# A change to a kernel

A Trainium2 kernel in Tile. Each change is traced through the code before it is run; then its result is given, and at the end why.

## The inputs

From the reference program:

~~~python
D_MODEL = 1024
BATCH = 1
SEQ = 512
DEPTH = 2
DEC_BATCH = 8
DEC_SEQ = 1
PAST_LEN = 4096
PAGE_SIZE = 128
N_MIXERS = 2
N_HGRN = (DEPTH + 1) // 2
N_POOL = DEPTH // 2
HGRN_EXPAND = 128
HGRN_HEADS = D_MODEL // HGRN_EXPAND
HGRN_DK = HGRN_EXPAND
HGRN_DV = D_MODEL // HGRN_HEADS
HGRN_KTOT = HGRN_HEADS * HGRN_DK
HGRN_VTOT = HGRN_HEADS * HGRN_DV
HGRN_CHUNK = 32
POOL_WINDOWS = (2, 4, 8, 16)
POOL_GROUPS = len(POOL_WINDOWS)
POOL_GW = D_MODEL // POOL_GROUPS
POOL_HIST = max(POOL_WINDOWS) - 1
D_FF = 4 * D_MODEL
EPS = 1e-6
kernel_name = "hgrn2_pool_interleaved_decode_step"
_drawn_inputs = setup_inputs
def setup_inputs(seed: int = 0) -> dict:
    key = jax.random.key(seed)
    ks = jax.random.split(key, 20)
    nrm = lambda k, shape, s: jax.random.normal(k, shape, jnp.float32) * s
    gain = lambda k, shape: 1.0 + nrm(k, shape, 0.05)
    return {
        "x_prompt": nrm(ks[0], (BATCH, SEQ, D_MODEL), 1.0),
        "x_sample": nrm(ks[1], (DEC_BATCH, DEC_SEQ, D_MODEL), 1.0),
        "state_hgrn": nrm(ks[2], (N_HGRN, DEC_BATCH, HGRN_HEADS, HGRN_DK, HGRN_DV), 0.5),
        "state_pool": nrm(ks[3], (N_POOL, DEC_BATCH, POOL_HIST, D_MODEL), 1.0),
        "hgrn_norm": gain(ks[4], (N_HGRN, D_MODEL)),
        "hgrn_w_in": nrm(ks[5], (N_HGRN, D_MODEL, 2 * HGRN_KTOT + 2 * HGRN_VTOT), D_MODEL ** -0.5),
        "hgrn_lb": nrm(ks[6], (N_HGRN + 1, HGRN_KTOT), 0.1),
        "hgrn_onorm": gain(ks[7], (N_HGRN, HGRN_VTOT)),
        "hgrn_w_out": nrm(ks[8], (N_HGRN, HGRN_VTOT, D_MODEL), HGRN_VTOT ** -0.5),
        "pool_norm": gain(ks[9], (N_POOL, D_MODEL)),
        "pool_w": nrm(ks[10], (N_POOL, POOL_GROUPS, POOL_GW, POOL_GW), POOL_GW ** -0.5),
        "pool_scale": gain(ks[11], (N_POOL, D_MODEL)),
        "mlp_norm": gain(ks[12], (DEPTH, D_MODEL)),
        "mlp_up": nrm(ks[13], (DEPTH, D_MODEL, D_FF), D_MODEL ** -0.5),
        "mlp_down": nrm(ks[14], (DEPTH, D_FF, D_MODEL), D_FF ** -0.5),
        "final_norm": gain(ks[15], (D_MODEL,)),
    }
def setup_inputs(seed=0):
    import zlib
    import numpy as np
    out = dict(_drawn_inputs(seed))
    spreads = {}
    factors = {}
    for name, (base, spread) in spreads.items():
        noise = np.random.default_rng([zlib.crc32(name.encode()), seed]).standard_normal(out[name].shape)
        drawn = base * np.exp(spread * noise) if base else spread * noise
        out[name] = __import__('jax').numpy.asarray(drawn.astype(out[name].dtype))
    for name, factor in factors.items():
        out[name] = (out[name] * factor).astype(out[name].dtype)
    return out
~~~

## The kernel

This version passes the check below.

~~~python
from contextlib import ExitStack
import numpy as np
import concourse.bass as bass
import concourse.tile as tile
from concourse import mybir
F32 = mybir.dt.float32
F32R = mybir.dt.float32r
U8 = mybir.dt.uint8
AF = mybir.ActivationFunctionType
ALU = mybir.AluOpType
PSUM = bass.MemoryType.PSUM
P = 128
D = 1024
NT = D // P
L = 512
NB = 8
T = L + NB
HT = T // 2
H = 8
NJ = L // P
NS = NB + 1
FF = 4096
NF = FF // P
G = 8
GATED = 5
AGAIN = 3
SOON = 3
SUMS = 2
SLOTS = 24
EXTRA = 2
DEPTH = 2
FIRST_STEPS = (5, 2, 1, 1, 2, 3, 2, 2)
STEPS, LAST_STEPS = (4, 2, 1, 1, 2, 2, 3, 2), (3, 2, 2, 1, 1, 1, 2, 1)
SAMPLE, LAST_SAMPLE = (6, 3, 4, 1, 1), (5, 2, 3, 0, 1)
STATE = (7, 4)
EARLY = 2
WARM = 14
HIST = 15
EPS = 1e-6
QS = float(P) ** -0.5
WINS = (2, 4, 8, 16)
V_HN, V_LB0, V_LB1, V_ON, V_PN, V_PS, V_M0, V_M1, V_FN = (8 * i for i in range(9))
K_ID = 0
K_INV = K_ID + P
K_END = K_INV + 4 * 16
LEVELS = (1, 4, 16)
M_LEV = {b: 384 * i for i, b in enumerate(LEVELS)}
M_END = 384 * 3
def _constants():
    n = np.zeros((P, K_END), np.float32)
    n[:, K_ID:K_ID + P] = np.eye(P)
    for i, w in enumerate(WINS):
        n[:, K_INV + 16 * i:K_INV + 16 * i + 16] = 1.0 / np.minimum(w, np.arange(16) + 1)
    m = np.zeros((P, M_END), np.float32)
    s = np.arange(P)
    for b in LEVELS:
        blk = P // (4 * b)
        one = np.zeros((P, blk, 6, b), np.float32)
        for k in range(blk):
            for i, run in enumerate((0, 1, 2, 0, 1, 0)):
                one[(s // (4 * b) == k) & (s // b % 4 == run), k, i, :] = 1
        one = one.reshape(P, 192)
        m[:, M_LEV[b]:M_LEV[b] + 384] = np.concatenate([one, one], 1)
    return n, m
def _order():
    mlp0 = 4 * H + NT
    n = 2 * G * (NF // G)
    pool = mlp0 + n
    mlp1 = pool + 2
    down = pool - NT
    out = [(i, False) for i in range(down + 2)]
    out += [(pool + c, None) for c in range(2)]
    out += [(i, False) for i in range(down + 2, pool)]
    out += [(i, True) for i in range(down, down + AGAIN)]
    out += [(mlp1 + m, m > 2) for m in range(G)]
    out += [(mlp1 + G + m, True) for m in range(SOON)]
    out += [(mlp1 + m, m % 2 == 0) for m in range(G)]
    out += [(i, False) for i in range(mlp1 + G + SOON, mlp1 + n)]
    return out
class _Mix:
    def __init__(self):
        self.now = 0
        self.sides = []
        self.running = False
    def spawn(self, steps, delay=0):
        self.sides.append([self.now + delay, steps])
        if not self.running:
            self._run()
    def tick(self):
        self.now += 1
        self._run()
    def _run(self):
        self.running = True
        for side in list(self.sides):
            while side[0] <= self.now:
                try:
                    side[0] = self.now + next(side[1])
                except StopIteration:
                    self.sides.remove(side)
                    break
        self.running = False
    def drain(self):
        while self.sides:
            self.tick()
def _kernel(ctx, tc, wall, xT, vec, kst, msk, s0, hist, y_o, sp_o, ss_o, pp_o, ps_o):
    nc = tc.nc
    ctx.enter_context(tc.manual_schedule(engines={mybir.EngineType.PE}))
    cp = ctx.enter_context(tc.tile_pool(name="const", bufs=1))
    rp = ctx.enter_context(tc.tile_pool(name="raw", bufs=3))
    sp = ctx.enter_context(tc.tile_pool(name="slots", bufs=SLOTS))
    pa = ctx.enter_context(tc.tile_pool(name="pa", bufs=2, space=PSUM))
    pr = ctx.enter_context(tc.tile_pool(name="pr", bufs=4, space=PSUM))
    mix = _Mix()
    taken = [0]
    extra = []
    lent = []
    def slot(shape, name):
        if extra and name in ("wh", "wl"):
            lent.append(extra.pop()(shape, F32R, name="wx", bufs=EXTRA))
            return lent[-1]
        taken[0] += 1
        assert taken[0] <= SLOTS, (name, taken)
        return sp.tile(shape, F32R, name=name, tag="s", bufs=SLOTS)
    def give(n):
        taken[0] -= n
    def free(w):
        for t in w:
            i = next((i for i, e in enumerate(lent) if e is t), None)
            if i is None:
                give(1)
            else:
                lent.pop(i)
                extra.append(mp.tile)
    def pair(name):
        t = slot([P, 2, T], name)
        return t[:, 0, :], t[:, 1, :]
    order = _order()
    raw, ahead, halved = [], [], [0]
    depth = [DEPTH]
    def load():
        if order:
            i, engine = order.pop(0)
            w = rp.tile([P, NT, P], F32, name="w")
            nc.sync.dma_start(w, wall[i].rearrange("p (k m) -> p k m", m=P))
            raw.append((w, engine))
    pool_w = []
    def split():
        w, engine = raw.pop(0)
        if engine is None:
            wh, wl = (pp.tile([P, NT, P], F32R, name=n, bufs=2) for n in ("poolwh", "poolwl"))
        else:
            wh, wl = slot([P, NT, P], "wh"), slot([P, NT, P], "wl")
        ks = slice(0, NT // 2), slice(NT // 2, NT)
        def low(wait):
            for k in ks:
                yield wait
                (nc.gpsimd if engine else nc.vector).tensor_tensor(wl[:, k], w[:, k], wh[:, k], op=ALU.subtract)
            halved[0] -= 1
        halved[0] += 1
        for k in ks:
            nc.scalar.copy(wh[:, k], w[:, k])
        mix.spawn(low(1 if mix.now > 16 and not engine and mix.now < 230 else 0))
        (pool_w if engine is None else ahead).append((wh, wl))
    def top_up():
        while raw and len(ahead) < depth[0] and taken[0] + 2 <= SLOTS + len(extra):
            split()
        while order and len(raw) < 2 and len(raw) + halved[0] < 3:
            load()
    def weights():
        while not ahead:
            split()
        got = ahead.pop(0)
        top_up()
        return got
    def tick():
        top_up()
        mix.tick()
    vt = cp.tile([P, 72], F32, name="vt")
    kt = cp.tile([P, K_END], F32, name="kt")
    x = cp.tile([P, NT, T], F32, name="x")
    ident = kt[:, K_ID:K_ID + P]
    nc.sync.dma_start(vt, vec)
    load()
    for i in range(NT):
        nc.sync.dma_start(x[:, i, :], xT[:, i, :])
    load()
    mean_w = cp.tile([P, P], F32, name="mean_w")
    nc.vector.memset(mean_w, 1.0 / D)
    head_w = cp.tile([P, P], F32, name="head_w")
    nc.vector.memset(head_w, 1.0 / P)
    eps_t = cp.tile([P, 1], F32, name="eps_t")
    nc.vector.memset(eps_t, EPS)
    lb = cp.tile([P, 8], F32, name="lb")
    lb1 = cp.tile([P, 8], F32, name="lb1")
    nlb1 = cp.tile([P, 8], F32, name="nlb1")
    lmax = cp.tile([P, 8], F32, name="lmax")
    le = cp.tile([P, 2, 8], F32, name="le")
    lsum = cp.tile([P, 8], F32, name="lsum")
    nc.vector.tensor_tensor(lmax, vt[:, V_LB0:V_LB0 + 8], vt[:, V_LB1:V_LB1 + 8], op=ALU.max)
    for i in range(2):
        nc.vector.tensor_tensor(le[:, i, :], vt[:, V_LB0 + 8 * i:V_LB0 + 8 * i + 8], lmax, op=ALU.subtract)
    nc.scalar.activation(le, le, AF.Exp)
    nc.scalar.activation(lmax[:, 0:1], eps_t, AF.Sqrt)
    nc.vector.tensor_tensor(lsum, le[:, 0, :], le[:, 1, :], op=ALU.add)
    nc.vector.reciprocal(lsum, lsum)
    nc.vector.tensor_tensor(lb, le[:, 0, :], lsum, op=ALU.mult)
    nc.vector.tensor_scalar(lb1, lb, -1.0, 1.0, op0=ALU.mult, op1=ALU.add)
    nc.vector.tensor_scalar(nlb1, lb1, -1.0, None, op0=ALU.mult)
    split()
    def halves(t):
        return t.rearrange("p (h n) -> p h n", h=2)
    def span(h):
        return slice(0, T) if h is None else slice(h * HT, (h + 1) * HT)
    def wide(t, h):
        return halves(t) if h is None else t[:, span(h)]
    def mm3(out, lhs, rhs, first, last):
        for n, (a, b) in enumerate(((0, 0), (0, 1), (1, 0))):
            for o, r in zip(out, rhs):
                nc.tensor.matmul(o, lhs[a], r[b], start=first and n == 0, stop=last and n == 2)
    def product(w, u, h=None):
        if h is None:
            acc = pa.tile([P, 2, 512], F32, name="acc")
            out, hs, step = [acc[:, 0, :HT], acc[:, 1, :HT]], (0, 1), 2
        else:
            acc = pr.tile([P, 512], F32, name="pr")
            out, hs, step = [acc[:, :HT]], (h,), 4
        for k in range(NT):
            mm3(out, [p[:, k, :] for p in w], [[p[:, span(i)] for p in u[k]] for i in hs], k == 0, k == NT - 1)
            if (k + 1) % step == 0:
                tick()
        return acc[:, :, :HT] if h is None else acc[:, :HT]
    def use(u, h=None):
        w = weights()
        acc = product(w, u, h)
        free(w)
        return acc
    def split_norm(u, i, g, h=None):
        gc = vt[:, g + i:g + i + 1]
        s = span(h)
        nc.scalar.activation(u[0][:, s], x[:, i, s], AF.Identity, scale=gc)
        nc.vector.scalar_tensor_tensor(u[1][:, s], x[:, i, s], gc, u[0][:, s], op0=ALU.mult, op1=ALU.subtract)
    def squares(state, pool, i, h=None, add_engine=None, apart=False):
        s = span(h)
        if "sum" not in state:
            state["sum"] = pool.tile([P, T], F32, name="sqs", bufs=SUMS)
            state["begun"] = set()
        new = not state["begun"] & ({h, None} if h is not None else {0, 1, None})
        state["begun"].add(h)
        sq = state["sum"] if new else pool.tile([P, T], F32, name="sq", bufs=2)
        nc.scalar.activation(sq[:, s], x[:, i, s], AF.Square)
        if apart:
            state["last"] = sq
        elif not new:
            (add_engine or nc.vector).tensor_tensor(state["sum"][:, s], state["sum"][:, s], sq[:, s], op=ALU.add)
    def rstd(r, state, pool, hs=(0, 1)):
        for h in hs:
            s = span(h)
            ps = pr.tile([P, 512], F32, name="pr")
            last = state.pop("last", None)
            nc.tensor.matmul(ps[:, :HT], mean_w, state["sum"][:, s], start=True, stop=last is None)
            if last is not None:
                nc.tensor.matmul(ps[:, :HT], mean_w, last[:, s], start=False, stop=True)
            t = pool.tile([P, HT], F32, name="Y" if pool is hp else "rs", bufs=5 if pool is hp else 2)
            nc.scalar.activation(t, ps[:, :HT], AF.Sqrt, bias=eps_t)
            nc.vector.reciprocal(r[:, s], t)
        yield 0
    hctx = ExitStack()
    hp = hctx.enter_context(tc.tile_pool(name="h", bufs=1))
    warm = hp.tile([P, NJ, P], F32, name="oT")[:, 0, :]
    nc.gpsimd.memset(warm, 0.0)
    ps = pr.tile([P, 512], F32, name="pr")
    for i in range(WARM):
        nc.tensor.matmul(ps[:, :P], warm, warm, start=True, stop=True)
    held = ExitStack()
    held.enter_context(tc.manual_schedule(engines={mybir.EngineType.PE, mybir.EngineType.DVE}))
    uin, parts = [], []
    with tc.manual_schedule(engines={mybir.EngineType.Activation}):
        for i in range(NT):
            uin.append(pair("u"))
            split_norm(uin[i], i, V_HN)
        split()
        for i, (n, b) in enumerate((("og", 1), ("z", 2), ("z", 2), ("sg", 2), ("sg", 2), ("f", 1), ("k", 1), ("gs", 1))):
            t = hp.tile([P, T], F32, name=n, bufs=b)
            parts.append(t)
            if i % 4 == 3:
                nc.vector.tensor_tensor(t, x[:, i, :], x[:, i, :], op=ALU.mult)
            else:
                nc.scalar.activation(t, x[:, i, :], AF.Square)
            if i % 2:
                nc.vector.tensor_tensor(t, t, parts[i - 1], op=ALU.add)
    load()
    mt = hp.tile([P, M_END], U8, name="mt")
    nc.sync.dma_start(kt, kst)
    for c in range(0, M_END, 384):
        mf = hp.tile([P, 384], F32, name="W", bufs=2)
        nc.sync.dma_start(mf, msk[:, c:c + 384])
        nc.gpsimd.tensor_copy(mt[:, c:c + 384], mf)
    v8 = cp.tile([P, H, NB], F32, name="v8")
    osm, gs8, og8, sq8 = (hp.tile([P, H, NS], F32, name=n) for n in ("osm", "gs8", "og8", "sq8"))
    A = hp.tile([P, NJ, P], F32, name="A")
    nc.gpsimd.memset(A, 0.0)
    half_w = hp.tile([P, NJ], F32, name="half_w")
    nc.gpsimd.memset(half_w, -0.5)
    ones = hp.tile([P, 1], F32, name="ones")
    nc.gpsimd.memset(ones, 1.0)
    on = [None] * H
    normed, came, whole = [], [], set()
    r1 = hp.tile([P, T], F32, name="r1")
    first = []
    def project():
        acc = first.pop(0) if first else [use(uin)]
        z = hp.tile([P, T], F32, name="z", bufs=2)
        for h, a in zip((None,) if len(acc) == 1 else (0, 1), acc):
            nc.vector.tensor_tensor(wide(z, h), a, wide(r1, h), op=ALU.mult)
        return z
    def gate_key(h, c):
        fz = early_z.pop(0) if early_z else project()
        sg = hp.tile([P, T], F32, name="sg", bufs=2)
        nc.scalar.activation(sg, fz, AF.Sigmoid)
        f = hp.tile([P, T], F32, name="f")
        nc.vector.tensor_scalar(f, sg, lb1[:, h:h + 1], lb[:, h:h + 1], op0=ALU.mult, op1=ALU.add)
        k = hp.tile([P, T], F32, name="k")
        nc.scalar.activation(k, sg, AF.Identity, scale=nlb1[:, h:h + 1], bias=lb1[:, h:h + 1])
        c.update(f=f, k=k, Y=[k], R=[f])
    def decay_keys(c):
        for b in LEVELS:
            n = L // b
            R = c["R"][-1]
            R2 = hp.tile([P, n // 2], F32, name=f"R{2 * b}")
            R4 = hp.tile([P, n // 4], F32, name=f"R{4 * b}", bufs=2)
            Y2 = hp.tile([P, L], F32, name="Y", bufs=5)
            nc.vector.tensor_tensor(R2, R[:, 0:n:2], R[:, 1:n:2], op=ALU.mult)
            decay(Y2, c["Y"][-1], R, b, 0)
            decay(Y2, Y2, R2, 2 * b, 0)
            nc.vector.tensor_tensor(R4, R2[:, 0::2], R2[:, 1::2], op=ALU.mult)
            c["Y"].append(Y2)
            c["R"].append(R4)
            yield 1
        R = c["R"][-1]
        Y2 = hp.tile([P, L], F32, name="Y", bufs=5)
        decay(Y2, c["Y"][-1], R, 64, 0)
        c["Y"].append(Y2)
        c["R128"] = hp.tile([P, NJ], F32, name="R128", bufs=2)
        nc.vector.tensor_tensor(c["R128"], R[:, 0::2], R[:, 1::2], op=ALU.mult)
    def runs(t, b, s=2):
        return t[:, :L].rearrange("p (k s b) -> p k s b", s=s, b=b)
    def times(out, a, R):
        nc.vector.tensor_tensor(out, a, R.unsqueeze(len(out.shape) - 1).broadcast_to(out.shape), op=ALU.mult)
    def decay(out, X, R, b, side):
        a, o = runs(X, b), runs(out, b)
        times(o[:, :, side, :], a[:, :, side, :], R[:, 1 - side:L // b:2])
        if X is not out:
            nc.scalar.copy(o[:, :, 1 - side, :], a[:, :, 1 - side, :])
    def query(c):
        qz = early_z.pop(0) if early_z else project()
        qg = hp.tile([P, T], F32, name="sg", bufs=2)
        nc.scalar.activation(qg, qz, AF.Sigmoid)
        q = c["q"] = hp.tile([P, 1 + T], F32, name="q", bufs=2)
        nc.gpsimd.memset(q[:, 0:1], 0.0)
        nc.vector.scalar_tensor_tensor(q[:, 1:], qz, QS, qg, op0=ALU.mult, op1=ALU.mult)
        c["X"], c["W"] = [q], []
        moving(c, 0)
    def moving(c, lev):
        b = LEVELS[lev]
        n = L // b
        R = c["R"][lev][:, :n].rearrange("p (k s) -> p k s", s=4)
        X = runs(c["X"][-1], b, 4)
        W = hp.tile([P, n // 4, 6, b], F32, name="W", bufs=2)
        X4 = hp.tile([P, L], F32, name="X", bufs=4)
        Xo = runs(X4, b, 4)
        nc.scalar.copy(W[:, :, 0:3, :], X[:, :, 1:4, :])
        times(W[:, :, 4, :], X[:, :, 3, :], R[:, :, 2])
        times(W[:, :, 3::2, :], W[:, :, 1::3, :], R[:, :, 1:2].broadcast_to([P, n // 4, 2]))
        nc.scalar.copy(Xo[:, :, 0, :], X[:, :, 0, :])
        times(Xo[:, :, 1, :], X[:, :, 1, :], R[:, :, 0])
        times(Xo[:, :, 2:4, :], W[:, :, 3::2, :], R[:, :, 0:1].broadcast_to([P, n // 4, 2]))
        c["X"].append(X4)
        c["W"].append(W)
    def level(c, lev):
        b = LEVELS[lev]
        Y = c["Y"][lev]
        Wf = c["W"][lev].rearrange("p k s b -> p (k s b)")
        Av = A.rearrange("p j (k s b) -> p (j k) s b", s=4, b=b)
        kk = L // b // 8
        mv = mt[:, M_LEV[b]:M_LEV[b] + 384].rearrange("p (k s b) -> p k s b", s=6, b=b)
        for jj in range(2):
            ps = pr.tile([P, 512], F32, name="pr")
            for j in range(2):
                t0 = jj * 2 + j
                nc.tensor.matmul(ps[:, j * 192:(j + 1) * 192], Y[:, t0 * P:(t0 + 1) * P], Wf[:, t0 * 192:(t0 + 1) * 192], start=True, stop=True)
            pv = ps[:, :384].rearrange("p (k s b) -> p k s b", s=6, b=b)
            s = 0
            for d in range(1, 4):
                n = 4 - d
                nc.vector.copy_predicated(
                    Av[:, jj * kk:(jj + 1) * kk, d:4, :].rearrange("p k s b -> p k (s b)"),
                    mv[:, :, s:s + n, :].rearrange("p k s b -> p k (s b)"),
                    pv[:, :, s:s + n, :].rearrange("p k s b -> p k (s b)"))
                s += n
    outs, gates = {}, {}
    def recurrence(h, c):
        d = FIRST_STEPS if h == 0 else STEPS if h < H - 1 else LAST_STEPS
        yield 1
        moving(c, 1)
        yield d[0] - 1
        level(c, 0)
        moving(c, 2)
        X128 = hp.tile([P, L], F32, name="X", bufs=4)
        decay(X128, c["X"][-1], c["R"][-1], 64, 1)
        yield d[1]
        level(c, 1)
        yield d[2]
        level(c, 2)
        yield d[3]
        v = c["v"]
        vps = pr.tile([P, NJ, P], F32, name="pr")
        for j in range(NJ):
            nc.tensor.transpose(vps[:, j, :], v[:, j * P:(j + 1) * P], ident)
        vT = hp.tile([P, NJ, P], F32, name="vT")
        nc.scalar.copy(vT, vps)
        kps = pr.tile([P, NJ, P], F32, name="pr")
        for j in range(NJ):
            nc.tensor.transpose(kps[:, j, :], c["Y"][-1][:, j * P:(j + 1) * P], ident)
        kT = hp.tile([P, NJ, P], F32, name="kT")
        nc.scalar.copy(kT, kps)
        yield d[4]
        ups = pr.tile([P, NJ, P], F32, name="pr")
        for j in range(NJ):
            nc.tensor.matmul(ups[:, j, :], kT[:, j, :], vT[:, j, :], start=True, stop=True)
        S = hp.tile([P, NJ, P], F32, name="S")
        nc.scalar.copy(S[:, 0, :], ups[:, 0, :])
        for j in range(1, NJ):
            nc.vector.scalar_tensor_tensor(S[:, j, :], S[:, j - 1, :], c["R128"][:, j:j + 1], ups[:, j, :], op0=ALU.mult, op1=ALU.add)
        nc.sync.dma_start(sp_o[:, h, :], S[:, NJ - 1, :])
        ps = pr.tile([P, 512], F32, name="pr")
        X, Y = c["X"][3], c["Y"][3]
        for j in range(NJ):
            nc.tensor.matmul(ps[:64, j * 64:(j + 1) * 64], Y[:, j * P:j * P + 64], X[:, j * P + 64:(j + 1) * P], start=True, stop=True)
        nc.scalar.copy(A[:64, :, 64:], ps[:64, :256].rearrange("p (j t) -> p j t", t=64))
        yield d[5]
        ops = pr.tile([P, NJ, P], F32, name="pr")
        for j in range(NJ):
            nc.tensor.matmul(ops[:, j, :], A[:, j, :], vT[:, j, :], start=True, stop=j == 0)
            if j:
                nc.tensor.matmul(ops[:, j, :], X128[:, j * P:(j + 1) * P], S[:, j - 1, :], start=False, stop=True)
        late_ps = pr.tile([P, 512], F32, name="pr")
        nc.tensor.matmul(late_ps[:, 0:1], S[:, NJ - 1, :], c["q"][:, L:L + 1], start=True, stop=True)
        ss = hp.tile([P, NJ], F32, name="ss", bufs=2)
        oT = hp.tile([P, NJ, P], F32, name="oT")
        for j in range(NJ):
            nc.scalar.activation(oT[:, j, :], ops[:, j, :], AF.Square, accum_out=ss[:, j:j + 1])
        ms = hp.tile([P, NJ], F32, name="ms", bufs=2)
        nc.gpsimd.tensor_scalar(ms, ss, 1.0 / P, EPS, op0=ALU.mult, op1=ALU.add)
        rs = hp.tile([P, NJ], F32, name="rs4", bufs=2)
        nc.gpsimd.tensor_tensor(rs, ms, half_w, op=ALU.pow)
        yield d[6]
        nc.vector.tensor_copy(osm[:, h, 0:1], late_ps[:, 0:1])
        came.append(h)
        if len(came) == 2 * H:
            mix.spawn(late())
        for j in range(NJ):
            nc.scalar.activation(oT[:, j, :], ops[:, j, :], AF.Identity, scale=rs[:, j:j + 1])
        yield d[7]
        ps = pr.tile([P, NJ, P], F32, name="pr")
        for j in range(NJ):
            nc.tensor.transpose(ps[:, j, :], oT[:, j, :], ident)
        o = hp.tile([P, L], F32, name="o", bufs=2)
        nc.scalar.copy(o, ps.rearrange("p j t -> p (j t)"))
        outs[h] = o
        gated(h)
    def samples(h, c):
        NH = NB // 2
        d = LAST_SAMPLE if h == H - 1 else SAMPLE
        st = [hp.tile([P, NH, P + 1], F32, name="st", bufs=2) for _ in range(2)]
        for a in range(2):
            nc.sync.dma_start(st[a][:, :, :P], s0[:, h, a * NH:(a + 1) * NH])
        f, k, q = c["f"][:, L:], c["k"][:, L:], c["q"][:, L + 1:]
        fkq = hp.tile([P, 4, NB], F32, name="fkq")
        nc.gpsimd.tensor_tensor(fkq[:, 0, :], k, q, op=ALU.mult)
        nc.gpsimd.tensor_tensor(fkq[:, 1, :], f, q, op=ALU.mult)
        nc.gpsimd.tensor_copy(fkq[:, 2, :], f)
        nc.gpsimd.tensor_copy(fkq[:, 3, :], k)
        yield d[0]
        ps = pr.tile([P, 512], F32, name="pr")
        nc.tensor.transpose(ps[:3 * NB, :P], fkq[:, 1:4, :].rearrange("p n b -> p (n b)"), ident)
        nc.tensor.matmul(ps[:3 * NB, P:P + 1], fkq[:, 0:3, :].rearrange("p n b -> p (n b)"), ones, start=True, stop=True)
        rows = hp.tile([3 * NB, P + 1], F32, name="rows")
        nc.scalar.copy(rows, ps[:3 * NB, :P + 1])
        dr = tc.dram_tile([3 * NB, P + 1], F32, name=f"rows{h}")
        nc.sync.dma_start(dr, rows)
        drs.append(dr)
        tq = []
        for a in range(2):
            t = hp.tile([P, NH, P + 1], F32, name="bc", bufs=2)
            nc.sync.dma_start(t, dr[a * NH:(a + 1) * NH, :].unsqueeze(0).broadcast_to([P, NH, P + 1]))
            tq.append(t)
        yield d[1]
        for a in range(2):
            nc.gpsimd.tensor_copy(st[a][:, :, P:P + 1], c["v"][:, L + a * NH:L + (a + 1) * NH].unsqueeze(2))
        nc.gpsimd.tensor_copy(v8[:, h, :], c["v"][:, L:])
        yield d[2]
        for a in range(2):
            nc.vector.tensor_tensor(tq[a], tq[a], st[a], op=ALU.mult)
            yield d[3]
        yield d[4]
        for a in range(2):
            nc.vector.reduce_sum(osm[:, h, 1 + a * NH:1 + (a + 1) * NH], tq[a], axis=mybir.AxisListType.X)
        came.append(h)
        if len(came) == 2 * H:
            mix.spawn(late())
    drs = []
    def new_states():
        NH = NB // 2
        for h in range(H):
            for a in range(2):
                b = slice(a * NH, (a + 1) * NH)
                st = sn.tile([P, NH, P], F32, name="st", bufs=2)
                nc.sync.dma_start(st, s0[:, h, b])
                tf, tk = (sn.tile([P, NH, P], F32, name="bc", bufs=4) for _ in range(2))
                for n, t in ((1, tf), (2, tk)):
                    nc.sync.dma_start(t, drs[h][n * NB + a * NH:n * NB + (a + 1) * NH, :P].unsqueeze(0).broadcast_to([P, NH, P]))
                yield STATE[0]
                nc.gpsimd.tensor_tensor(st, st, tf, op=ALU.mult)
                nc.gpsimd.tensor_tensor(tk, tk, v8[:, h, b].unsqueeze(2).broadcast_to([P, NH, P]), op=ALU.mult)
                nc.gpsimd.tensor_tensor(st, st, tk, op=ALU.add)
                yield STATE[1]
                nc.sync.dma_start(ss_o[:, h, b], st)
        states.clear()
    def late():
        nc.vector.tensor_tensor(sq8, osm, osm, op=ALU.mult)
        yield 1
        n = H * NS
        ps = pr.tile([P, 512], F32, name="pr")
        nc.tensor.matmul(ps[:n, 0:1], sq8.rearrange("p h n -> p (h n)"), head_w[:, 0:1], start=True, stop=True)
        nr = hp.tile([n, 1], F32, name="nr")
        nc.vector.tensor_scalar(nr, ps[:n, 0:1], EPS, None, op0=ALU.add)
        nc.gpsimd.tensor_tensor(nr, nr, half_w[:n, 0:1], op=ALU.pow)
        yield 2
        nd = hp.tile([n, n], F32, name="nd")
        nc.vector.tensor_scalar(nd, ident[:n, :n], nr, float(P), op0=ALU.mult, op1=ALU.mult)
        nps = pr.tile([P, H, NS], F32, name="pr")
        nc.tensor.matmul(nps.rearrange("p h n -> p (h n)"), head_w[:n, :], nd, start=True, stop=True)
        nc.vector.tensor_tensor(og8, osm, nps, op=ALU.mult)
        normed.append(True)
        late_out(range(H))
    def late_out(hs):
        hs = [h for h in hs if normed and on[h] and h not in whole]
        whole.update(hs)
        for h in hs:
            nc.vector.tensor_tensor(og8[:, h, :], og8[:, h, :], gs8[:, h, :], op=ALU.mult)
        for h in hs:
            nc.scalar.copy(on[h][0][:, L - 1:], og8[:, h, :])
        for h in hs:
            nc.vector.tensor_tensor(on[h][1][:, L - 1:], og8[:, h, :], on[h][0][:, L - 1:], op=ALU.subtract)
    def gate(h):
        gz = project()
        gs = hp.tile([P, T], F32, name="gs")
        nc.scalar.activation(gs, gz, AF.Sigmoid)
        def rest():
            yield 1
            nc.vector.tensor_scalar(gs8[:, h, :], gs[:, L - 1:], vt[:, V_ON + h:V_ON + h + 1], None, op0=ALU.mult)
            gates[h] = gs
            gated(h)
        mix.spawn(rest())
    def gated(h):
        if h in gates and h in outs:
            mix.spawn(output(h))
    def output(h):
        og = hp.tile([P, T], F32, name="og")
        s = slice(0, L - 1)
        nc.vector.scalar_tensor_tensor(og[:, s], outs[h][:, 1:], vt[:, V_ON + h:V_ON + h + 1], gates[h][:, s], op0=ALU.mult, op1=ALU.mult)
        on[h] = pair("on")
        nc.scalar.copy(on[h][0][:, s], og[:, s])
        yield 1
        nc.vector.tensor_tensor(on[h][1][:, s], og[:, s], on[h][0][:, s], op=ALU.subtract)
        late_out([h])
    means = [pr.tile([P, 512], F32, name="pr") for _ in range(2)]
    def mean(i):
        for h in range(2):
            nc.tensor.matmul(means[h][:, :HT], mean_w, parts[i][:, span(h)], start=i == 1, stop=i == NT - 1)
    def means_in():
        for i in range(1, NT - 2, 2):
            mean(i)
            yield 1
        mean(NT - 1)
        for h in range(2):
            t = hp.tile([P, HT], F32, name="Y", bufs=5)
            nc.scalar.activation(t, means[h][:, :HT], AF.Sqrt, bias=eps_t)
            nc.vector.reciprocal(r1[:, span(h)], t)
    mix.spawn(means_in(), 5)
    first = [[use(uin)], [use(uin)]]
    w = weights()
    first.append([product(w, uin, h) for h in range(2)])
    free(w)
    early_z = [project() for _ in range(3)]
    for h in range(H):
        c = {}
        gate_key(h, c)
        if h:
            mix.spawn(decay_keys(c))
            query(c)
        else:
            query(c)
            mix.spawn(decay_keys(c))
        mix.spawn(recurrence(h, c))
        mix.spawn(samples(h, c), 1)
        c["v"] = early_z.pop(0) if early_z else project()
        if h < GATED:
            gate(h)
    for h in range(GATED, H):
        gate(h)
    mix.drain()
    held.close()
    give(NT)
    hctx.close()
    np_ = ctx.enter_context(tc.tile_pool(name="norm", bufs=1))
    def new_r():
        return np_.tile([P, T], F32, name="r2", bufs=2)
    u = []
    state = {}
    early = [weights() for _ in range(EARLY)]
    for h in range(2):
        for m, w in enumerate(early):
            nc.vector.tensor_tensor(x[:, m, span(h)], x[:, m, span(h)], product(w, on, h), op=ALU.add)
    for w in early:
        free(w)
    for m in range(NT):
        if m >= EARLY:
            acc = use(on)
            nc.vector.tensor_tensor(halves(x[:, m, :]), halves(x[:, m, :]), acc, op=ALU.add)
        u.append(pair("u"))
        split_norm(u[m], m, V_M0)
        squares(state, np_, m)
    give(H)
    r = new_r()
    mix.spawn(rstd(r, state, np_), 3)
    mp = ctx.enter_context(tc.tile_pool(name="m", bufs=2))
    extra += [mp.tile] * EXTRA
    sctx, steady = ExitStack(), ExitStack()
    sn = sctx.enter_context(tc.tile_pool(name="states", bufs=1))
    states = [True]
    mix.spawn(new_states(), 8)
    steady.enter_context(tc.manual_schedule(engines={mybir.EngineType.SP}))
    def mlp(u, r, after, full, apart=False, before_last=None):
        for g in range(NF // G):
            if g == NF // G - 1 and before_last:
                before_last()
            a = []
            def up_part(m, h):
                acc = use(u, h)
                def rest():
                    s = span(h)
                    if len(a) == m:
                        a.append(pair("a"))
                    t = mp.tile([P, T], F32, name="t")
                    nc.vector.scalar_tensor_tensor(wide(t, h), acc, 0.0, wide(r, h), op0=ALU.max, op1=ALU.mult)
                    nc.scalar.activation(t[:, s], t[:, s], AF.Square)
                    nc.scalar.copy(a[m][0][:, s], t[:, s])
                    nc.vector.tensor_tensor(a[m][1][:, s], t[:, s], a[m][0][:, s], op=ALU.subtract)
                return rest
            def down_part(m, w, h):
                acc = product(w, a, h)
                xs = wide(x[:, m, :], h)
                nc.vector.tensor_tensor(xs, xs, acc, op=ALU.add)
            soon = []
            if g == 0 and apart:
                for h in range(2):
                    rest = None
                    for m in range(G):
                        then = up_part(m, h)
                        if rest:
                            rest()
                        rest = then
                    rest()
                    for m in range(SOON if h == 0 else 0):
                        soon.append(weights())
                        down_part(m, soon[m], 0)
            else:
                for m in range(G):
                    up_part(m, None)()
            last = g == NF // G - 1
            if last:
                give(NT)
            for m in range(full if last else NT):
                w = soon[m] if m < len(soon) else weights()
                down_part(m, w, 1 if m < len(soon) else None)
                free(w)
                if last:
                    after(m, None)
            if last:
                kept = {}
                for m in range(full, NT):
                    w = weights()
                    down_part(m, w, 0)
                    if m < AGAIN:
                        free(w)
                    else:
                        kept[m] = w
                    after(m, 0)
                depth[0] = 1
                for m in [*range(AGAIN, NT), *range(full, AGAIN)]:
                    w = kept[m] if m in kept else weights()
                    down_part(m, w, 1)
                    free(w)
                    after(m, 1)
                    if m == NT - 1:
                        depth[0] = DEPTH
            give(G)
    E = HIST + HT
    ht = rp.tile([P, NT, HIST, NB], F32, name="w")
    nc.sync.dma_start(ht, hist)
    hsum = cp.tile([P, NT, NB], F32, name="hsum")
    pp = pe = ph = None
    def open_pool():
        nonlocal pp, pe, ph
        assert not states
        steady.close()
        sctx.close()
        pp = ctx.enter_context(tc.tile_pool(name="pool", bufs=1))
        pe = pp.tile([P, NT, HIST + T], F32, name="pe")
        nc.gpsimd.memset(pe[:, :, :HIST], 0.0)
        ph = pp.tile([P, NT, NB], F32, name="ph")
    for gi, w in enumerate(WINS):
        nc.vector.reduce_sum(hsum[:, 2 * gi:2 * gi + 2], ht[:, 2 * gi:2 * gi + 2, HIST - w + 1:, :].rearrange("p t j b -> p t b j"), axis=mybir.AxisListType.X)
    r_p = new_r()
    state_p, state_m, state_f = {}, {}, {}
    u1, zs = [], {}
    def unpooled(i, h):
        zh = pp.tile([P, HT + NB], F32R, name="zh", bufs=4)
        zl = pp.tile([P, HT + NB], F32R, name="zl", bufs=4)
        gc = vt[:, V_PN + i:V_PN + i + 1]
        nc.scalar.activation(zh[:, :HT], x[:, i, span(h)], AF.Identity, scale=gc)
        nc.vector.scalar_tensor_tensor(zl[:, :HT], x[:, i, span(h)], gc, zh[:, :HT], op0=ALU.mult, op1=ALU.subtract)
        if h == 1:
            nc.scalar.copy(zh[:, HT:], hsum[:, i, :])
            nc.vector.tensor_tensor(zl[:, HT:], hsum[:, i, :], zh[:, HT:], op=ALU.subtract)
        zs[i, h] = zh, zl
    def mapped(gi, h):
        n = HT + NB * h
        w = pool_w[gi // 2]
        acc = pa.tile([P, 2, 512], F32, name="acc")
        for m in range(2):
            for k in range(2):
                c = gi % 2 * 4 + m * 2 + k
                mm3([acc[:, m, :n]], [p[:, c, :] for p in w], [[p[:, :n] for p in zs[2 * gi + k, h]]], k == 0, k == 1)
        for m in range(2):
            i = 2 * gi + m
            sc = vt[:, V_PS + i:V_PS + i + 1]
            nc.scalar.activation(pe[:, i, HIST + h * HT:HIST + (h + 1) * HT], acc[:, m, :HT], AF.Identity, scale=sc)
            if h == 1:
                nc.scalar.activation(ph[:, i, :], acc[:, m, HT:n], AF.Identity, scale=sc)
        yield 0
    def windows(gi, h, n):
        w = WINS[gi]
        ii = slice(2 * gi, 2 * gi + 2)
        pg = pe[:, ii, h * HT:h * HT + E]
        xg = x[:, ii, span(h)]
        (nc.vector if h else nc.gpsimd).tensor_tensor(pg[:, :, HIST:], pg[:, :, HIST:], r_p[:, span(h)].unsqueeze(1).broadcast_to([P, 2, HT]), op=ALU.mult)
        nc.gpsimd.tensor_tensor(xg, xg, pg[:, :, HIST:], op=ALU.subtract)
        hi = E if h == 0 else HIST + L - HT
        s, d, b = pg, 1, HIST - (w - 1)
        while d < w:
            b += d
            s2 = pp.tile([P, 2, E], F32, name="s", bufs=3)
            nc.vector.tensor_tensor(s2[:, :, b:hi], s[:, :, b:hi], s[:, :, b - d:hi - d], op=ALU.add)
            s, d = s2, 2 * d
        c = w if h == 0 else 0
        nc.vector.scalar_tensor_tensor(xg[:, :, c:hi - HIST], s[:, :, HIST + c:hi], 1.0 / w, xg[:, :, c:hi - HIST], op0=ALU.mult, op1=ALU.add)
        t = pp.tile([P, 2, 16], F32, name="few", bufs=2)
        if h == 0:
            inv = kt[:, K_INV + 16 * gi:K_INV + 16 * gi + w].unsqueeze(1).broadcast_to([P, 2, w])
            nc.vector.tensor_tensor(t[:, :, :w], s[:, :, HIST:HIST + w], inv, op=ALU.mult)
            nc.vector.tensor_tensor(xg[:, :, :w], xg[:, :, :w], t[:, :, :w], op=ALU.add)
        else:
            nc.vector.tensor_tensor(t[:, :, :NB], pg[:, :, hi:], ph[:, ii, :], op=ALU.add)
            nc.vector.scalar_tensor_tensor(xg[:, :, L - HT:], t[:, :, :NB], 1.0 / w, xg[:, :, L - HT:], op0=ALU.mult, op1=ALU.add)
        for i in (2 * gi, 2 * gi + 1):
            if h == 0:
                u1.append(pair("u"))
            split_norm(u1[i], i, V_M1, h)
            squares(state_m, np_, i, h, add_engine=nc.gpsimd if h == 0 or n < 2 else nc.vector)
    def pool_states():
        n = HIST + NB
        tok = pp.tile([P, NT, n], F32, name="tok")
        nc.gpsimd.tensor_tensor(tok, x[:, :, L - HIST:], r_p[:, L - HIST:].unsqueeze(1).broadcast_to([P, NT, n]), op=ALU.mult)
        nc.gpsimd.tensor_tensor(tok, tok, vt[:, V_PN:V_PN + NT].unsqueeze(2).broadcast_to([P, NT, n]), op=ALU.mult)
        nc.sync.dma_start(pp_o, tok[:, :, :HIST])
        nc.sync.dma_start(ps_o[:, :, :HIST - 1, :], hist[:, :, 1:, :])
        nc.sync.dma_start(ps_o[:, :, HIST - 1, :], tok[:, :, HIST:])
    def pool_half(h):
        yield from rstd(r_p, state_p, np_, (h,))
        if h == 1:
            pool_states()
        for n, gi in enumerate((0, 1, 2, 3) if h == 0 else (2, 3, 0, 1)):
            yield 1 if n == 0 else 2
            windows(gi, h, n)
        if h == 0:
            r_m.append(new_r())
        mix.spawn(rstd(r_m[0], state_m, np_, (h,)), 8 if h == 0 else 14)
    done = [set(), set()]
    def after_mlp0(m, h):
        squares(state_p, np_, m, h, add_engine=nc.gpsimd)
        unpooled(m, h)
        done[h].add(m)
        if m ^ 1 in done[h]:
            mix.spawn(mapped(m // 2, h), 4)
        if len(done[h]) == NT:
            mix.spawn(pool_half(h), 3)
    r_m = []
    mlp(u, r, after_mlp0, 0, before_last=open_pool)
    r_f = new_r()
    def final(h):
        yield from rstd(r_f, state_f, np_, (h,))
        for i in range(NT):
            if h == 0:
                yield 1
            y = pe[:, i, h * HT:(h + 1) * HT]
            engine = nc.gpsimd if h == 1 and i % 3 == 2 else nc.vector
            engine.tensor_tensor(y, y, r_f[:, span(h)], op=ALU.mult)
            if i % 2:
                nc.sync.dma_start(y_o[:, i - 1:i + 1, span(h)], pe[:, i - 1:i + 1, h * HT:(h + 1) * HT])
    def after_mlp1(m, h):
        squares(state_f, np_, m, h, apart=h == 1 and m == NT - 1)
        s = span(h)
        nc.scalar.activation(pe[:, m, s], x[:, m, s], AF.Identity, scale=vt[:, V_FN + m:V_FN + m + 1])
        if m == NT - 1:
            mix.spawn(final(h), 3 if h == 0 else 0)
    mlp(u1, r_m[0], after_mlp1, AGAIN, True)
    mix.drain()
def _chunks(w_in, w_out, up, down, pool):
    out = []
    def cols(w, c):
        return w[:, c * P:(c + 1) * P].reshape(-1, P, P).transpose(1, 0, 2)
    for h in range(H):
        for part in (1, 0, 2):
            out.append(cols(w_in, part * H + h))
        if h < GATED:
            out.append(cols(w_in, 3 * H + h))
    for h in range(GATED, H):
        out.append(cols(w_in, 3 * H + h))
    for m in range(NT):
        out.append(cols(w_out, m))
    for layer in range(2):
        for g in range(NF // G):
            for m in range(G):
                out.append(cols(up[layer], g * G + m))
            for m in range(NT):
                out.append(cols(down[layer][g * G * P:(g + 1) * G * P], m))
        if layer == 0:
            t = pool.reshape(4, 2, P, 2, P).transpose(0, 3, 1, 2, 4).reshape(2, 8, P, P)
            out += [c.transpose(1, 0, 2) for c in t]
    return np.stack([c.reshape(P, D) for c in out])
def _columns(v):
    return np.asarray(v).reshape(-1, NT, P).transpose(2, 0, 1).reshape(P, -1)
def kernel(x_prompt, x_sample, state_hgrn, state_pool, hgrn_norm, hgrn_w_in, hgrn_lb, hgrn_onorm,
           hgrn_w_out, pool_norm, pool_w, pool_scale, mlp_norm, mlp_up, mlp_down, final_norm):
    import concourse.bacc as bacc
    from concourse.bass_utils import run_bass_kernel_spmd
    a = np.asarray
    x = np.concatenate([a(x_prompt)[0], a(x_sample)[:, 0]], 0)
    kst, msk = _constants()
    ins = {
        "wall": _chunks(a(hgrn_w_in)[0], a(hgrn_w_out)[0], a(mlp_up), a(mlp_down), a(pool_w)[0]),
        "xT": x.T.reshape(NT, P, T).transpose(1, 0, 2),
        "vec": np.concatenate([_columns(v) for v in (hgrn_norm, hgrn_lb, hgrn_onorm, pool_norm, pool_scale, mlp_norm, final_norm)], 1),
        "kst": kst,
        "msk": msk,
        "s0": a(state_hgrn)[0].transpose(3, 1, 0, 2),
        "hist": a(state_pool)[0].transpose(2, 1, 0).reshape(NT, P, HIST, NB).transpose(1, 0, 2, 3),
    }
    outs = {
        "y_o": (P, NT, T),
        "sp_o": (P, H, P),
        "ss_o": (P, H, NB, P),
        "pp_o": (P, NT, HIST),
        "ps_o": (P, NT, HIST, NB),
    }
    nc = bacc.Bacc("TRN2", target_bir_lowering=False, num_devices=1)
    ins = {n: np.ascontiguousarray(v) for n, v in ins.items()}
    args = [nc.dram_tensor(n, v.shape, mybir.dt.from_np(v.dtype), kind="ExternalInput").ap() for n, v in ins.items()]
    args += [nc.dram_tensor(n, s, F32, kind="ExternalOutput").ap() for n, s in outs.items()]
    with tile.TileContext(nc, schedule_with_timeline_sim=True) as tc:
        with ExitStack() as ctx:
            _kernel(ctx, tc, *args)
    got = run_bass_kernel_spmd(nc, [ins], core_ids=[0]).results[0]
    y = got["y_o"].transpose(1, 0, 2).reshape(D, T).T
    sp = got["sp_o"].transpose(1, 0, 2)[None, None]
    ss = got["ss_o"].transpose(2, 1, 3, 0)[None]
    pp = got["pp_o"].transpose(2, 1, 0).reshape(1, 1, HIST, D)
    ps = got["ps_o"].transpose(3, 2, 1, 0).reshape(1, NB, HIST, D)
    return tuple(np.ascontiguousarray(v) for v in (y[None, :L], y[L:, None], sp, ss, pp, ps))
~~~

## The check

Each version is built for the chip and then run in the instruction-level simulator with its race detector on. The run must end, and the outputs must be finite and agree with the reference within bounds. A version can fail by a data race, a semaphore race, a deadlock, NaN or inf, wrong values, a read of memory that it has not written, or a refusal by the build. The simulator fills memory that was never written with NaN and refuses most reads of bytes that still belong to an earlier tile. Tile gives a tile its slot at its first write; tiles of one tag take their slots in the order in which the code first writes them, while other ready work may be reordered; a deadlock over slots is found when the kernel is built.

## Change 1, to the kernel above

~~~diff
--- before.py
+++ after.py
@@ -29,9 +29,9 @@
 SLOTS = 24
 EXTRA = 2
 DEPTH = 2
-FIRST_STEPS = (5, 2, 1, 1, 2, 3, 2, 2)
-STEPS, LAST_STEPS = (4, 2, 1, 1, 2, 2, 3, 2), (3, 2, 2, 1, 1, 1, 2, 1)
-SAMPLE, LAST_SAMPLE = (6, 3, 4, 1, 1), (5, 2, 3, 0, 1)
+FIRST_STEPS = (6, 2, 2, 2, 2, 2, 3, 2)
+STEPS, LAST_STEPS = (6, 2, 2, 2, 2, 2, 3, 2), (3, 2, 2, 1, 1, 1, 2, 1)
+SAMPLE, LAST_SAMPLE = (4, 4, 4, 1, 1), (5, 2, 3, 0, 1)
 STATE = (7, 4)
 EARLY = 2
 WARM = 14
@@ -260,7 +260,7 @@
             nc.tensor.matmul(ps[:, :HT], mean_w, state["sum"][:, s], start=True, stop=last is None)
             if last is not None:
                 nc.tensor.matmul(ps[:, :HT], mean_w, last[:, s], start=False, stop=True)
-            t = pool.tile([P, HT], F32, name="Y" if pool is hp else "rs", bufs=5 if pool is hp else 2)
+            t = pool.tile([P, HT], F32, name="Y" if pool is hp else "rs", bufs=6 if pool is hp else 2)
             nc.scalar.activation(t, ps[:, :HT], AF.Sqrt, bias=eps_t)
             nc.vector.reciprocal(r[:, s], t)
         yield 0
@@ -279,7 +279,7 @@
             uin.append(pair("u"))
             split_norm(uin[i], i, V_HN)
         split()
-        for i, (n, b) in enumerate((("og", 1), ("z", 2), ("z", 2), ("sg", 2), ("sg", 2), ("f", 1), ("k", 1), ("gs", 1))):
+        for i, (n, b) in enumerate((("og", 1), ("z", 3), ("z", 3), ("sg", 2), ("sg", 2), ("f", 1), ("k", 1), ("gs", 1))):
             t = hp.tile([P, T], F32, name=n, bufs=b)
             parts.append(t)
             if i % 4 == 3:
@@ -309,7 +309,7 @@
     first = []
     def project():
         acc = first.pop(0) if first else [use(uin)]
-        z = hp.tile([P, T], F32, name="z", bufs=2)
+        z = hp.tile([P, T], F32, name="z", bufs=3)
         for h, a in zip((None,) if len(acc) == 1 else (0, 1), acc):
             nc.vector.tensor_tensor(wide(z, h), a, wide(r1, h), op=ALU.mult)
         return z
@@ -328,7 +328,7 @@
             R = c["R"][-1]
             R2 = hp.tile([P, n // 2], F32, name=f"R{2 * b}")
             R4 = hp.tile([P, n // 4], F32, name=f"R{4 * b}", bufs=2)
-            Y2 = hp.tile([P, L], F32, name="Y", bufs=5)
+            Y2 = hp.tile([P, L], F32, name="Y", bufs=6)
             nc.vector.tensor_tensor(R2, R[:, 0:n:2], R[:, 1:n:2], op=ALU.mult)
             decay(Y2, c["Y"][-1], R, b, 0)
             decay(Y2, Y2, R2, 2 * b, 0)
@@ -337,7 +337,7 @@
             c["R"].append(R4)
             yield 1
         R = c["R"][-1]
-        Y2 = hp.tile([P, L], F32, name="Y", bufs=5)
+        Y2 = hp.tile([P, L], F32, name="Y", bufs=6)
         decay(Y2, c["Y"][-1], R, 64, 0)
         c["Y"].append(Y2)
         c["R128"] = hp.tile([P, NJ], F32, name="R128", bufs=2)
@@ -584,7 +584,7 @@
             yield 1
         mean(NT - 1)
         for h in range(2):
-            t = hp.tile([P, HT], F32, name="Y", bufs=5)
+            t = hp.tile([P, HT], F32, name="Y", bufs=6)
             nc.scalar.activation(t, means[h][:, :HT], AF.Sqrt, bias=eps_t)
             nc.vector.reciprocal(r1[:, span(h)], t)
     mix.spawn(means_in(), 5)
~~~

### Trace

1. The diff, in order.
- `FIRST_STEPS`, `STEPS` and `SAMPLE` get new delays. They decide at which tick of `_Mix` each part of `recurrence` and `samples` is emitted. `LAST_STEPS` and `LAST_SAMPLE` keep their values.
- Tag `Y` in `rstd`, `decay_keys` (twice) and `means_in`: 5 slots to 6, 2048 bytes each.
- Tag `z` in the warm-up `parts` list and in `project`: 2 slots to 3, 2080 bytes each.

2. Space. Growth is 2048 + 2080 = 4128 bytes per partition.
- `const`: 288 + 768 + 16640 + 1024 + 32 + 160 + 64 + 256 + 256 = 19488.
- `raw`: 3 × 4096 = 12288. `slots`: 24 × 4160 = 99840. Running total 131616.
- `h`, large tags: oT 2048, og 2080, z 6240, sg 4160, f/k/gs 6240, W 6144, A 2048, r1 2080, Y 12288, q 4224, X 8192, vT/kT/S 6144, o 4096, st 4160, bc 4160, which is 74304.
- `h`, small tags: mt 1152, four 288s 1152, half_w/ones 64, R family 2688, R128 64, ss/ms/rs4 192, fkq 128, rows 544, nr/nd 320, which is 6304.
- Total 131616 + 80608 = 212224. The Trainium skill's SBUF page gives about 208 KiB usable, 212992 bytes. It fits with about 600 bytes left.

3. Clock. `product` with `h is None` ticks at k = 1, 3, 5, 7, so one `project` is four ticks. Let R_h be the tick at which `recurrence(h)` is spawned. Head 0 takes f, q and v from `early_z`, so R_1 − R_0 = gate 4 + f 4 + q 4 = 12. For heads 1 to 4 the spacing is v, gate, f, q = 16. From R_5 to R_6 and from R_6 to R_7 it is v, f, q = 12.

4. New recurrence times after R_h, for heads 0 to 6: `moving(c, 1)` 1, `level(c, 0)` 6, level 1 at 8, level 2 at 10, `vT`/`kT` 12, `S` 14, `ops` 16, `osm` 19, `outs[h] = o` 21. The old `FIRST_STEPS` ended at 18.

5. Do the `Y` slots suffice? With spacing 12 the next head writes its four `Y` tiles at 8, 9, 10, 11. The old head holds four until level 1 at 8, then three, then two after level 2 at 10. Live counts peak at six. Closed by the sixth slot.

6. Do the `z` slots suffice? Head 0's `v` is read by the transposes at 12 and by `samples` at 9. Later `z` writes fall at 4, 8 and 12, the last emitted after that product's final tick. The third one is the first that can need v's slot, and by then the tick-12 transposes stand on PE. For spacing 16, v is written at 4, then gate 8, f 12, q 16; its slot is needed at 16 at the earliest. Closed.

7. `W` (2 slots): the third write, at 6, follows `level(c, 0)`, which reads the first. The next head's first write is at 12 or 16, after level 2 at 10. `k` (1 slot) is read by level 0 at 6, and the next `k` comes at 8 at the earliest. Both hold.

8. `samples` with the new `SAMPLE`: 1 loads and `fkq`, 5 `rows`, 9 copies of `v`, 13 and 14 multiplies, 16 reduction. The next head starts at 13 or later; its `st` loads wait for reads at 13 and 14, and nothing before those reads needs the new loads. Closed.

9. Tag `gs` has one slot: `gs = hp.tile([P, T], F32, name="gs")` in a pool with `bufs=1`. Its last reader is `output(h)`, `gates[h][:, s]`, on DVE. Is head 0's reader emitted before anything that needs head 1's `gs`?
- `gate(0)` writes `gs` at R_0 + 4, and `gates[0]` is set at 5.
- `outs[0] = o` comes at R_0 + 21. `gated(0)` then spawns `output(0)` while `_run` is active. `_run` iterates over `list(self.sides)`, a copy, and `spawn` does not run it, so `output(0)` begins at tick 22.
- `gate(1)`: R_1 = 12, v to 16, gate product to 20. `nc.scalar.activation(gs, gz, AF.Sigmoid)` is emitted at 20, and `rest()` yields 1.
- At tick 21 `rest()` emits `nc.vector.tensor_scalar(gs8[:, h, :], gs[:, L - 1:], ...)` for head 1.

10. DVE is inside `held`, `manual_schedule(engines={PE, DVE})`, so its emitted order stands. DVE has at tick 21 the read of gs(1), and at tick 22 the `scalar_tensor_tensor` that reads gs(0). gs(1)'s first write needs the only slot, which gs(0) gives up after the tick-22 instruction. The tick-21 instruction needs gs(1) written. That is a cycle: DVE at 21 waits for ACT's sigmoid, which waits for the slot, which waits for DVE at 22.

11. Could the order inside tick 21 rescue it? `recurrence(0)` stands earlier in `sides` than `rest`, but it only appends `output(0)`; `rest` still runs in the same copied list. With the old steps `outs[0]` came at 18 and `output(0)` at 19, before the activation at 20. The cycle therefore comes from the new delays.

12. Other heads for `gs`: head 1's reader is at R_1 + 22 = 34, and `gate(2)` writes at R_2 + 8 = 36, in order. Heads 2 and 3 have the same distance. The gates after the loop follow `outs` closely enough. Only the pair 0 and 1 is crossed.

13. `A` is one tile, written by `level` and read by `ops`. Head 6 reads it at R_6 + 16. Head 7 keeps `LAST_STEPS`, so its `level(c, 0)` comes at R_7 + 3 = R_6 + 15. Head 7's `copy_predicated` overwrites head 6's level-0 entries one tick before head 6's `ops` matmul, and tracked order follows code order. Head 6's output would be finite and wrong, if the program ran.

14. Weighing. The space fits and the enlarged tags hold. Two faults remain: the slot cycle on `gs`, and the overwrite of `A`. The cycle holds on every schedule, since DVE's order is fixed and the tag has one slot, and slot deadlocks are found at the build, before any value is computed. The forecast is a deadlock over the `gs` slot between heads 0 and 1, with the wrong values of head 6 never reached.

Verdict before the run: it deadlocks (chance of passing: 3 in 100).

### Result

The version deadlocked.

~~~text
DeadlockException: Deadlock detected!
Tile q_1687 (needed by I-1688, InstMemset from kernel.py::359) is waiting for a slot of tag 'q' (without tag= or offset=, a tile's tag is its name) of pool 'h' (bufs=2); all of that tag's slots are held by q_1250, q_772.
Tile st_1288 (needed by I-1290, InstDMACopy from kernel.py::476) is waiting for a slot of tag 'st' (without tag= or offset=, a tile's tag is its name) of pool 'h' (bufs=2); all of that tag's slots are held by st_811, st_812.
Tile w_1131 (needed by I-1132, InstDMACopy from kernel.py::144) is waiting for a slot of tag 'w' (without tag= or offset=, a tile's tag is its name) of pool 'raw' (bufs=3); all of that tag's slots are held by w_1016, w_787, w_904.
Tile gs_1010 (needed by I-1011, InstActivation from kernel.py::558) is waiting for a slot of tag 'gs' (without tag= or offset=, a tile's tag is its name) of pool 'h' (bufs=1); all of that tag's slots are held by gs_537.
If the tiles on a line above must be live at the same time, raise bufs= for their tag or give some of them another tag.
  line 882, in kernel: with tile.TileContext(nc, schedule_with_timeline_sim=True) as tc:
~~~

## Trying a fix

Steps 9 to 11 found this: `gs_1010` waits for the only `gs` slot, held by `gs_537`; the lines for `q`, `st` and `w` likely follow. `FIRST_STEPS` must put `output(0)` by tick 20. Step 13's overwrite of `A` needs a later `LAST_STEPS` start.

~~~diff
--- before.py
+++ after.py
@@ -30,6 +30,6 @@
 EXTRA = 2
 DEPTH = 2
-FIRST_STEPS = (6, 2, 2, 2, 2, 2, 3, 2)
-STEPS, LAST_STEPS = (6, 2, 2, 2, 2, 2, 3, 2), (3, 2, 2, 1, 1, 1, 2, 1)
+FIRST_STEPS = (6, 2, 2, 2, 2, 2, 2, 1)
+STEPS, LAST_STEPS = (6, 2, 2, 2, 2, 2, 3, 2), (5, 2, 2, 1, 1, 1, 2, 1)
 SAMPLE, LAST_SAMPLE = (4, 4, 4, 1, 1), (5, 2, 3, 0, 1)
 STATE = (7, 4)
~~~

Head 0's `outs` comes at 19 and `output(0)` at 20, before head 1's `gs` sigmoid is emitted. Head 7's first `level` moves to R_6 + 17, after head 6's `ops` at 16, which also releases its `X128`. Head 7's `oT` at R_6 + 24 follows head 6's transposes at 21. Space stays at 212224 bytes; a second `gs` slot would not fit. The thin margin and other shared slots are the remaining risk; passing is likely. Chance of passing: 87 in 100.

The patched version passed the check.

The run confirms that the version with both delay changes builds and passes; it was not run on a chip. The patch cures the `gs` cycle for the check. It keeps the added `Y` and `z` slots, and gives up one tick in each of head 0's last two waits and starts head 7's levels two ticks later. The `LAST_STEPS` part was not tested alone, so its need rests on the code.

## Why change 1 failed

The rule comes from the code: with one slot and a fixed DVE order, the old tile's last reader has to stand on DVE before the new tile's first. In the kernel before the change, `FIRST_STEPS` summed to 18, which kept that order.

For `A` the rule is code order: a read takes the latest write emitted before it. The old `STEPS` put head 6's `ops` at R_6 + 12, before head 7's `level(c, 0)`.

On a chip. The build stops while the instructions are being ordered, so no program exists and nothing reaches a chip.

The trace in hindsight. Steps 9 to 11 decided it, and the run bore them out. Tick 22 in step 9 is the latest start of `output(0)`: a `spawn` from `top_up` after tick 21 may run it sooner, but still after the read by `rest()`.

The space sum of step 2 is borne out so far as the fit goes, since the patched version keeps the six `Y` and three `z` slots. The second fault, in step 13, was never run alone. The patched version does not have it: head 7's `level(c, 0)` now comes at R_6 + 17, after head 6's `ops` at R_6 + 16.

To carry over. When emission delays change in a kernel whose DVE order is fixed, compare for each tag the tick of the last reader of the tile whose slot is reused with the ticks of the new tile's first write and first reader, head by head, the irregular first and last pairs included. Do the same for a tile, such as `A`, that is shared by all heads and updated in place.
